# Release of the raw weight ring in the streamed column-pair product: matmul order inside the direct and seven-product quads, and the load waits on the sync engine

A Trainium2 kernel in raw Bass, reviewed for correctness before it was run.

## The reference

~~~python
import math
import jax, jax.numpy as jnp
from jax import lax
import numpy as np
D_MODEL = 4096
BATCH = 1
SEQ = 256
DEPTH = 1
MLA_HEADS = 16
Q_LORA_RANK = 1024
KV_LORA_RANK = 512
QK_NOPE_DIM = 128
QK_ROPE_DIM = 64
QK_HEAD_DIM = QK_NOPE_DIM + QK_ROPE_DIM
V_HEAD_DIM = 128
MLA_WIDTH = MLA_HEADS * V_HEAD_DIM
ROPE_THETA = 10000.0
Q_BLOCK = 128
DIL_GROUPS = ((128, 1), (512, 4), (2048, 16))
N_DIL_GROUPS = 3
DSWA_HEADS_PER_GROUP = 8
DSWA_HEADS = N_DIL_GROUPS * DSWA_HEADS_PER_GROUP
DSWA_HEAD_DIM = 128
DSWA_QKV_WIDTH = DSWA_HEADS * DSWA_HEAD_DIM
DSWA_WIDTH = DSWA_HEADS_PER_GROUP * DSWA_HEAD_DIM
REL_BUCKETS = 32
REL_MAX_DISTANCE = 1024
DEEPNORM_ALPHA = (2.0 * DEPTH) ** 0.25
DEEPNORM_BETA = (8.0 * DEPTH) ** -0.25
LN_EPS = 1e-5
RMS_EPS = 1e-6
NEG_INF = -1e30
IN_SPLITS = (
    Q_LORA_RANK,
    KV_LORA_RANK + QK_ROPE_DIM,
    DSWA_QKV_WIDTH,
    DSWA_QKV_WIDTH,
    DSWA_QKV_WIDTH,
    MLA_WIDTH,
    DSWA_WIDTH,
    D_MODEL,
    D_MODEL,
)
IN_WIDTH = sum(IN_SPLITS)
IN_OFFSETS = tuple(int(v) for v in np.cumsum(IN_SPLITS)[:-1])
DSWA_V_START = IN_OFFSETS[3]
DSWA_V_END = IN_OFFSETS[4]
kernel_name = "hybrid_mla_dilated_window_encoder_layer"
def layer_norm(x, g, b):
    xf = x.astype(jnp.float32)
    mu = jnp.mean(xf, axis=-1, keepdims=True)
    xc = xf - mu
    var = jnp.mean(xc * xc, axis=-1, keepdims=True)
    return (xc * lax.rsqrt(var + LN_EPS) * g.astype(jnp.float32) + b.astype(jnp.float32)).astype(x.dtype)
def rms_norm(x, g):
    xf = x.astype(jnp.float32)
    y = xf * lax.rsqrt(jnp.mean(xf * xf, axis=-1, keepdims=True) + RMS_EPS)
    return (y * g.astype(jnp.float32)).astype(x.dtype)
def rope(t, cos, sin):
    half = t.shape[-1] // 2
    t1 = t[..., :half].astype(jnp.float32)
    t2 = t[..., half:].astype(jnp.float32)
    return jnp.concatenate([t1 * cos - t2 * sin, t2 * cos + t1 * sin], axis=-1).astype(t.dtype)
def t5_bucket(rel):
    nb = REL_BUCKETS // 2
    max_exact = nb // 2
    n = jnp.abs(rel)
    nf = jnp.maximum(n, 1).astype(jnp.float32)
    large = max_exact + (jnp.log(nf / max_exact) / math.log(REL_MAX_DISTANCE / max_exact)
                         * (nb - max_exact)).astype(jnp.int32)
    large = jnp.minimum(large, nb - 1)
    return jnp.where(rel > 0, nb, 0) + jnp.where(n < max_exact, n, large)
def mla_attention(q_a, kv_a, q_a_norm_g, w_q_b, kv_a_norm_g, w_kv_b):
    B, S, _ = q_a.shape
    q = (rms_norm(q_a, q_a_norm_g) @ w_q_b).reshape(B, S, MLA_HEADS, QK_HEAD_DIM)
    q_nope, q_pe = q[..., :QK_NOPE_DIM], q[..., QK_NOPE_DIM:]
    c_kv, k_pe = kv_a[..., :KV_LORA_RANK], kv_a[..., KV_LORA_RANK:]
    kv = (rms_norm(c_kv, kv_a_norm_g) @ w_kv_b).reshape(B, S, MLA_HEADS, QK_NOPE_DIM + V_HEAD_DIM)
    k_nope, v = kv[..., :QK_NOPE_DIM], kv[..., QK_NOPE_DIM:]
    pos = jnp.arange(S, dtype=jnp.float32)
    inv_freq = 1.0 / (ROPE_THETA ** (jnp.arange(0, QK_ROPE_DIM, 2, dtype=jnp.float32) / QK_ROPE_DIM))
    ang = pos[:, None] * inv_freq[None, :]
    cos, sin = jnp.cos(ang), jnp.sin(ang)
    q_pe = rope(q_pe, cos[None, :, None, :], sin[None, :, None, :])
    k_pe = rope(k_pe, cos[None], sin[None])
    scale = QK_HEAD_DIM ** -0.5
    n_blk = S // Q_BLOCK
    def to_blocks(t):
        return jnp.moveaxis(t.reshape(B, n_blk, Q_BLOCK, t.shape[2], t.shape[3]), 1, 0)
    def attend(blk):
        qn_b, qp_b = blk
        s = (jnp.einsum('bqhd,bkhd->bhqk', qn_b, k_nope)
             + jnp.einsum('bqhd,bkd->bhqk', qp_b, k_pe)).astype(jnp.float32) * scale
        p = jax.nn.softmax(s, axis=-1)
        return jnp.einsum('bhqk,bkhd->bqhd', p.astype(v.dtype), v)
    o = lax.map(attend, (to_blocks(q_nope), to_blocks(q_pe)))
    return jnp.moveaxis(o, 0, 1).reshape(B, S, MLA_WIDTH)
def dilated_band_attention(q, k, v, bias_tab, window, dil):
    B, S, H, Dh = q.shape
    half = window // (2 * dil)
    L = -(-S // (half * dil)) * half
    nb = L // half
    Sp = L * dil
    pad = ((0, 0), (0, Sp - S), (0, 0), (0, 0))
    def to_res(t):
        return jnp.pad(t, pad).reshape(B, L, dil, H, Dh).transpose(0, 2, 1, 3, 4)
    def band(t):
        widths = [(0, 0), (0, 0), (half, half)] + [(0, 0)] * (t.ndim - 3)
        tb = jnp.pad(t, widths).reshape(t.shape[:2] + (nb + 2, half) + t.shape[3:])
        return jnp.concatenate([tb[:, :, :-2], tb[:, :, 1:-1], tb[:, :, 2:]], axis=3)
    qr = to_res(q).reshape(B, dil, nb, half, H, Dh)
    kb = band(to_res(k))
    vb = band(to_res(v))
    valid = (jnp.arange(Sp) < S).reshape(L, dil).T[None]
    kvalid = band(valid)
    steps = jnp.arange(3 * half)[None, :] - half - jnp.arange(half)[:, None]
    in_band = jnp.abs(steps) <= half
    bias = jnp.transpose(bias_tab[t5_bucket(steps * dil)], (2, 0, 1)).astype(jnp.float32)
    s = jnp.einsum('brnqhd,brnkhd->brnhqk', qr, kb).astype(jnp.float32) * (Dh ** -0.5) + bias
    mask = in_band & kvalid[:, :, :, None, None, :]
    s = jnp.where(mask, s, NEG_INF)
    m = jnp.max(s, axis=-1, keepdims=True)
    p = jnp.exp(s - m)
    den = jnp.sum(p, axis=-1, keepdims=True)
    o = jnp.einsum('brnhqk,brnkhd->brnqhd', (p / den).astype(v.dtype), vb)
    lse = (m + jnp.log(den))[..., 0]
    o = o.reshape(B, dil, L, H, Dh).transpose(0, 2, 1, 3, 4).reshape(B, Sp, H, Dh)[:, :S]
    lse = lse.transpose(0, 1, 2, 4, 3).reshape(B, dil, L, H).transpose(0, 2, 1, 3).reshape(B, Sp, H)[:, :S]
    return o, lse
def dilated_mixture(dq, dk, dv, rel_bias):
    B, S, _ = dq.shape
    q = dq.reshape(B, S, DSWA_HEADS, DSWA_HEAD_DIM)
    k = dk.reshape(B, S, DSWA_HEADS, DSWA_HEAD_DIM)
    v = dv.reshape(B, S, DSWA_HEADS, DSWA_HEAD_DIM)
    outs, lses = [], []
    for g, (window, dil) in enumerate(DIL_GROUPS):
        hs = slice(g * DSWA_HEADS_PER_GROUP, (g + 1) * DSWA_HEADS_PER_GROUP)
        o, lse = dilated_band_attention(q[:, :, hs], k[:, :, hs], v[:, :, hs], rel_bias[:, hs], window, dil)
        outs.append(o)
        lses.append(lse)
    w = jax.nn.softmax(jnp.stack(lses, axis=0), axis=0)
    mix = jnp.sum(w[..., None] * jnp.stack(outs, axis=0).astype(jnp.float32), axis=0)
    return mix.astype(dq.dtype).reshape(B, S, DSWA_WIDTH)
def setup_inputs(seed: int = 0) -> dict:
    key = jax.random.key(seed)
    ks = jax.random.split(key, 16)
    f32 = jnp.float32
    x = jax.random.normal(ks[0], (BATCH, SEQ, D_MODEL), f32)
    emb_ln_g = 1.0 + 0.02 * jax.random.normal(ks[1], (D_MODEL,), f32)
    emb_ln_b = 0.02 * jax.random.normal(ks[2], (D_MODEL,), f32)
    rel_bias = 0.5 * jax.random.normal(ks[3], (REL_BUCKETS, DSWA_HEADS), f32)
    col_scale = jnp.ones((IN_WIDTH,), f32).at[DSWA_V_START:DSWA_V_END].set(DEEPNORM_BETA)
    w_in = jax.random.normal(ks[4], (DEPTH, D_MODEL, IN_WIDTH), f32) * (D_MODEL ** -0.5) * col_scale
    q_a_norm_g = 1.0 + 0.02 * jax.random.normal(ks[5], (DEPTH, Q_LORA_RANK), f32)
    w_q_b = jax.random.normal(ks[6], (DEPTH, Q_LORA_RANK, MLA_HEADS * QK_HEAD_DIM), f32) * (Q_LORA_RANK ** -0.5)
    kv_a_norm_g = 1.0 + 0.02 * jax.random.normal(ks[7], (DEPTH, KV_LORA_RANK), f32)
    kv_col_scale = jnp.tile(jnp.concatenate([jnp.ones((QK_NOPE_DIM,), f32),
                                             jnp.full((V_HEAD_DIM,), DEEPNORM_BETA, f32)]), MLA_HEADS)
    w_kv_b = (jax.random.normal(ks[8], (DEPTH, KV_LORA_RANK, MLA_HEADS * (QK_NOPE_DIM + V_HEAD_DIM)), f32)
              * (KV_LORA_RANK ** -0.5) * kv_col_scale)
    w_o_mla = jax.random.normal(ks[9], (DEPTH, MLA_WIDTH, D_MODEL), f32) * (MLA_WIDTH ** -0.5) * DEEPNORM_BETA
    w_o_dswa = jax.random.normal(ks[10], (DEPTH, DSWA_WIDTH, D_MODEL), f32) * (DSWA_WIDTH ** -0.5) * DEEPNORM_BETA
    w_out = jax.random.normal(ks[11], (DEPTH, D_MODEL, D_MODEL), f32) * (D_MODEL ** -0.5) * DEEPNORM_BETA
    ln_g = 1.0 + 0.02 * jax.random.normal(ks[12], (DEPTH, D_MODEL), f32)
    ln_b = 0.02 * jax.random.normal(ks[13], (DEPTH, D_MODEL), f32)
    return {"x": x, "emb_ln_g": emb_ln_g, "emb_ln_b": emb_ln_b, "rel_bias": rel_bias,
            "w_in": w_in, "q_a_norm_g": q_a_norm_g, "w_q_b": w_q_b, "kv_a_norm_g": kv_a_norm_g,
            "w_kv_b": w_kv_b, "w_o_mla": w_o_mla, "w_o_dswa": w_o_dswa, "w_out": w_out,
            "ln_g": ln_g, "ln_b": ln_b}
def reference(x, emb_ln_g, emb_ln_b, rel_bias, w_in, q_a_norm_g, w_q_b, kv_a_norm_g,
              w_kv_b, w_o_mla, w_o_dswa, w_out, ln_g, ln_b):
    h = layer_norm(x, emb_ln_g, emb_ln_b)
    for l in range(DEPTH):
        proj = h @ w_in[l]
        q_a, kv_a, dq, dk, dv, g_mla, g_dswa, r_mla, r_dswa = jnp.split(proj, IN_OFFSETS, axis=-1)
        a = mla_attention(q_a, kv_a, q_a_norm_g[l], w_q_b[l], kv_a_norm_g[l], w_kv_b[l])
        y_mla = (a * jax.nn.silu(g_mla)) @ w_o_mla[l]
        b = dilated_mixture(dq, dk, dv, rel_bias)
        y_dswa = (b * jax.nn.silu(g_dswa)) @ w_o_dswa[l]
        merged = jax.nn.sigmoid(r_mla) * y_mla + jax.nn.sigmoid(r_dswa) * y_dswa
        out = merged @ w_out[l]
        h = layer_norm(DEEPNORM_ALPHA * h + out, ln_g[l], ln_b[l])
    return h
_drawn_inputs = setup_inputs
def setup_inputs(seed=0):
    import zlib
    import numpy as np
    out = dict(_drawn_inputs(seed))
    spreads = {}
    factors = {'emb_ln_g': 2.775,
     'emb_ln_b': 2.823,
     'rel_bias': 8.0,
     'w_in': 4.713,
     'q_a_norm_g': 8.0,
     'w_q_b': 8.0,
     'kv_a_norm_g': 8.0,
     'w_kv_b': 7.679,
     'w_o_mla': 8.0,
     'w_o_dswa': 7.627,
     'w_out': 5.752,
     'ln_g': 2.875,
     'ln_b': 2.879}
    for name, (base, spread) in spreads.items():
        noise = np.random.default_rng([zlib.crc32(name.encode()), seed]).standard_normal(out[name].shape)
        drawn = base * np.exp(spread * noise) if base else spread * noise
        out[name] = __import__('jax').numpy.asarray(drawn.astype(out[name].dtype))
    for name, factor in factors.items():
        out[name] = (out[name] * factor).astype(out[name].dtype)
    return out
~~~

## The kernel before

This version passed the check below.

Parts that the change does not touch are left out, as marked.

~~~python
import numpy as np
from contextlib import ExitStack, contextmanager
import concourse.bass as bass
from concourse import mybir
F32 = mybir.dt.float32
F32R = mybir.dt.float32r
ALU = mybir.AluOpType
ACT = mybir.ActivationFunctionType
AX = mybir.AxisListType
P = 128
D = 4096
SEQ = 256
TT = SEQ // P
Q_RANK, KV_RANK = 1024, 512
MLA_HEADS, NOPE, ROPE, HD = 16, 128, 64, 128
QHD = NOPE + ROPE
MLA_W = MLA_HEADS * HD
GROUPS = ((128, 1), (512, 4), (2048, 16))
NG, GH = len(GROUPS), 8
DS_W = GH * HD
QKV_W = NG * DS_W
BUCKETS, MAX_DIST = 32, 1024
ALPHA = 2.0 ** 0.25
LN_EPS, RMS_EPS, NEG = 1e-5, 1e-6, -1e30
MLA_SCALE, DS_SCALE = QHD ** -0.5, HD ** -0.5
COL_QA = 0
COL_KVA = COL_QA + Q_RANK
COL_DQ = COL_KVA + KV_RANK + ROPE
COL_DK = COL_DQ + QKV_W
COL_DV = COL_DK + QKV_W
COL_GM = COL_DV + QKV_W
COL_GD = COL_GM + MLA_W
COL_RM = COL_GD + DS_W
COL_RD = COL_RM + D
RES, LEN = TT, P
NDR, NDL = 2 * RES - 1, 2 * LEN - 1
ROWLEN = NDR * NDL
PITCH = 768
CW = 512
RING = 4
XPARTS = D // CW
AHEAD = 3
Z_CUTS = (0, 2, 4, 8, 16, 24, 32)
WARM = 3
KT = D // P
QUAD = CW // HD
UNIT_Q = 2 * QHD
KV_PAIRS, OTHER_PAIRS, GATE_PAIRS = 6, 2, 7
PAIRS = KV_PAIRS + OTHER_PAIRS + GATE_PAIRS
QUADS = KT // 2
BLOCK_COLS = [COL_DK + CW * n for n in range(2 * KV_PAIRS)] + [COL_GM + CW, COL_GM + 2 * CW, COL_GM + 3 * CW, COL_RD + 7 * CW] \
    + [COL_RM + CW + CW * n for n in range(2 * GATE_PAIRS)]
K_BLOCK, V_BLOCK, GM_BLOCK = 0, KV_PAIRS, 2 * KV_PAIRS
RM_BLOCK = GM_BLOCK + 2 * OTHER_PAIRS
RD_BLOCKS = [RM_BLOCK + GATE_PAIRS + n for n in range(GATE_PAIRS)] + [GM_BLOCK + 3]
SEVEN = tuple(range(2, QUADS - 1, 2))
NQ = PAIRS * QUADS
RAWS, HIS = 4, 3
def is_seven(g):
    return g % QUADS in SEVEN
def hi_buffer(g):
    return 0 if g == 0 else (g + 1) % HIS
def sevens_before(g):
    return sum(is_seven(n) for n in range(g))
def splits_before(g):
    return g + sevens_before(g)
def pair_loads(p):
    return [(0, 2, BLOCK_COLS[2 * p])] if BLOCK_COLS[2 * p + 1] == BLOCK_COLS[2 * p] + CW else \
        [(i, 1, BLOCK_COLS[2 * p + i]) for i in range(2)]
def quad_arrivals(g):
    return 16 * sum(len(pair_loads(n // QUADS)) for n in range(g % RAWS, g + 1, RAWS))
def gated_pieces(p):
    if p < KV_PAIRS + OTHER_PAIRS - 1:
# ... lines 74 to 86 left out
def bucket_table():
# ... lines 88 to 95 left out
    table[b, np.arange(rel.size)] = 1.0
    for g, (window, dil) in enumerate(GROUPS):
        ok = (n % dil == 0) & (n <= window // 2)
        table[BUCKETS + g] = np.where(ok, 0.0, NEG)
# ... lines 100 to 155 left out
SECTIONS, NSLOTS, NCHUNKS = sections()
SEC = {s.name: s for s in SECTIONS}
# ... lines 158 to 166 left out
def slots_of(section):
    n = 0
    for ci, c in enumerate(section.chunks):
        for j in range(c.slots):
            yield c, ci, j, n
# ... lines 172 to 187 left out
VECTOR_STEPS = {"mla": 3, "dswa": 36, "out": 8}
POOL_STEPS = {"mla": 2}
T_STEPS = (("qa0", 6), ("qa0", 10), ("qa0", 14), ("kva0", 4), ("kva0", 8), ("kva0", 12), ("kva1", 12))
LAST_BLOCKS = D // CW
LAST_STORES = tuple((t, first, n) for t in range(TT) for first, n in ((0, 1), (1, 2), (3, 2), (5, 2), (7, 1)))
ROWS_LO = 32
ROWS = ROWS_LO + 3
def z_piece_of(k):
    return [n for n, end in enumerate(Z_CUTS[1:]) if k < end][0]
def bias_dmas(head):
    return TT if head < QUAD else 1
def bias_arrivals(head):
    return 16 * sum(bias_dmas(n) for n in range(head + 1) if n % 2 == head % 2)
def program(nc, x, emb_g, emb_b, rel_bias, w_in, qa_g, w_qb, kva_g, w_kvb, w_om, w_od, w_out, ln_g, ln_b, out):
# ... lines 202 to 205 left out
    blocks_d = nc.dram_tensor("pair_blocks", (2 * PAIRS, P, TT, CW), F32).ap()
    bias_rows_d = nc.dram_tensor("bias_rows", (NG * GH, PITCH), F32).ap()
    with ExitStack() as ctx:
        K = 1024
        base = (nc.sbuf_base + 31) // 32 * 32
        OPER = base
        RINGS = OPER + 64 * K
        R_A = RINGS + 48 * K
        R_B = R_A + 32 * K
        R_C = R_B + 16 * K
        SMALL = R_C + 32 * K
        def sb(name, at_, shape, dt=F32):
            return nc.alloc_sbuf_tensor_at(name, shape, dt, offset=at_).ap()
        oper_hi = sb("oper_hi", OPER, [P, KT, SEQ], F32R)
        oper_lo = sb("oper_lo", OPER + 32 * K, [P, KT, SEQ], F32R)
        w_raw = sb("w_raw", RINGS, [P, RING, 2 * CW])
        w_hi = sb("w_hi", RINGS + 16 * K, [P, RING, 2 * CW], F32R)
# ... lines 223 to 229 left out
        relb = sb("relb", R_B + 8 * K, [BUCKETS + NG, NG * GH])
        t_hi = sb("t_hi", R_A, [P, len(SEVEN), 4, P], F32R)
        t_lo = sb("t_lo", R_A + 14 * K, [P, len(SEVEN), 4, P], F32R)
        h_pair = sb("h_pair", R_A + 28 * K, [P, 2, SEQ])
        t_val = sb("t_val", R_A + 30 * K, [P, 4, P])
        q_raw = [sb(f"q_raw{n}", at_, [P, 4, CW]) for n, at_ in enumerate((R_B, R_B + 8 * K, RINGS + 32 * K, RINGS + 40 * K))]
        q_low = [sb(f"q_low{n}", at_, [P, 4, CW], F32R) for n, at_ in enumerate((R_B, R_B + 8 * K, RINGS + 32 * K, RINGS + 40 * K))]
        q_hi = [sb(f"q_hi{n}", at_, [P, 7, CW], F32R) for n, at_ in enumerate((R_C, RINGS, RINGS + 14 * K))]
        q_sum = [sb(f"q_sum{n}", R_C + 32 * K + 3328 + n * 6 * K, [P, 3, CW]) for n in range(2)]
        q_sum_low = [sb(f"q_sum_low{n}", R_C + 32 * K + 3328 + n * 6 * K, [P, 3, CW], F32R) for n in range(2)]
# ... lines 240 to 268 left out
        NV = 2 * KT + Q_RANK // P + KV_RANK // P
# ... lines 270 to 277 left out
        TAIL = o + 3328
# ... lines 279 to 306 left out
        acc = [ctx.enter_context(nc.psum_tensor(f"acc{n}", [P, TT, CW], F32)) for n in range(2)]
        BK = [ctx.enter_context(nc.psum_tensor(f"bank{n}", [P, CW], F32)) for n in range(4)]
        bA, bB, bC, bD = BK
        def sem(name):
            return ctx.enter_context(nc.semaphore(name))
# ... lines 312 to 334 left out
        (r_sig, merged, mT_ps, m_hi, m_lo, h_done, ln_zeroed, ln_raw_loaded, ln_hi, ln_lo,
         last_ps, last_taken, shift_ready, shift_ps, shift_rows_ready, offsets_ps, y_done, stored) = (
            sem(n) for n in ("r_sig", "merged", "mT_ps", "m_hi", "m_lo", "h_done",
                             "ln_zeroed", "ln_raw_loaded", "ln_hi", "ln_lo", "last_ps", "last_taken", "shift_ready", "shift_ps",
                             "shift_rows_ready", "offsets_ps", "y_done", "stored"))
        q_loaded = [sem(f"q_loaded{n}") for n in range(RAWS)]
        (t_step, t_made, t_hi_ready, t_lo_ready, sum_step, sums_ready, q_hi_ready, q_lo_ready, quad_done, p1_out, u_done, c_done,
         c_gated, blocks_stored, fourth_stored, raw_free, sig_m_loaded, sig_d_loaded) = (
            sem(n) for n in ("t_step", "t_made", "t_hi_ready", "t_lo_ready", "sum_step", "sums_ready", "q_hi_ready", "q_lo_ready",
                             "quad_done", "p1_out", "u_done", "c_done", "c_gated", "blocks_stored", "fourth_stored", "raw_free",
                             "sig_m_loaded", "sig_d_loaded"))
        emb_loaded, x_again, ln_g_loaded = ([sem(f"{name}{n}") for n in range(2)] for name in ("emb_loaded", "x_again", "ln_g_loaded"))
        x_rows = x[0].rearrange("(p t) d -> p t d", t=TT)
        out_rows = out[0].rearrange("(p t) d -> p t d", t=TT)
        weights = {"in": w_in[0], "qb": w_qb[0], "kvb": w_kvb[0], "om": w_om[0], "od": w_od[0], "out": w_out[0]}
        left = {"h": (oper_hi, oper_lo), "qa": (qa_hi, qa_lo), "kva": (kva_hi, kva_lo), "am": (am_hi, am_lo),
                "b": (b_hi, b_lo)}
        block = ctx.enter_context(nc.Block())
        def tok(t):
            return slice(t * P, (t + 1) * P)
        def offsets(t, n):
            return (acc[0][:, 0, :], acc[0][:, 1, :], bA[:, :], bB[:, :], bC[:, :], acc[1][:, 0, :], acc[1][:, 1, :])[(t * LAST_BLOCKS + n) % 7]
        def store(engine, t, first, n):
            cols = slice(first * CW, (first + n) * CW)
            engine.wait_ge(y_done, t * LAST_BLOCKS + first + n)
            engine.dma_start(out_rows[:, t, cols], resid[:, t, cols]).then_inc(stored, 16)
        side_banks = [b[:, :] for b in BK]
        acc_banks = [acc[n][:, t, :] for n in range(2) for t in range(TT)]
        def direct_banks(p):
            return side_banks if p % 2 == 0 else acc_banks
        def mixed_banks(p):
            return direct_banks(p + 1)
        def slot_index(section, i, n):
            return at(i, section.per_slot, section.slot0 + n)
        def chunk_index(section, i, ci):
            return at(i, section.per_chunk, section.chunk0 + ci)
        def wait_slot_done(engine, section, i, n):
            engine.wait_ge(slot_done, at(i, section.per_slot, section.slot0 + n + 1))
        def wait_before_rewrite(engine, semaphore, section, i, n):
            if i is not None or section.slot0 + n >= RING:
                engine.wait_ge(semaphore, at(i, section.per_slot, section.slot0 + n - RING + 1))
        def merge_block(i, c):
            return 0 if i is not None else {"yd6": 6, "yd_last": 7}[c.side]
        def merged_tiles(i, c, j):
            return bass.ds(i * 4 + 2 * (j - 2), 2) if i is not None else slice(4 * merge_block(i, c) + 2 * (j - 2), 4 * merge_block(i, c) + 2 * (j - 1))
        def chunk_ahead(si, n):
            s = SECTIONS[si]
            if n < s.per_slot:
                return [c for c, ci, j, m in slots_of(s) if m == n][0]
            if si + 1 == len(SECTIONS) or s.name == "start":
                return None
            c = SECTIONS[si + 1].chunks[0]
            assert s.turns is None or (c.kt, c.width) == (s.chunks[0].kt, s.chunks[0].width)
            return c
        @block.sync
        def _(sp):
            for n in range(XPARTS):
                cols = slice(n * D // XPARTS, (n + 1) * D // XPARTS)
                sp.dma_start(x_sb[:, :, cols], x_rows[:, :, cols]).then_inc(x_loaded[n], 16)
            sp.wait_ge(x_loaded[XPARTS - 4], 16)
            def quad_loads():
                for g in range(NQ):
                    p, q = g // QUADS, g % QUADS
                    if g == 0:
                        sp.wait_ge(rows_stored, 16)
                    elif g in (2, 3):
                        sp.wait_ge(slot_done, SEC["start"].per_slot - (2 if g == 2 else 0))
                    elif g >= RAWS and is_seven(g - RAWS):
                        sp.wait_ge(raw_free, sevens_before(g - RAWS) + 1)
                    elif g >= RAWS:
                        sp.wait_ge(quad_done, g - RAWS + 1)
                    for i, n, col in pair_loads(p):
                        rows = w_in[0][2 * q * P:(2 * q + 2) * P, col:col + n * CW]
                        sp.dma_start(q_raw[g % RAWS].rearrange("p (a i) n -> p a (i n)", a=2)[:, :, i * CW:(i + n) * CW],
                                     rows.rearrange("(a p) n -> p a n", p=P)).then_inc(q_loaded[g % RAWS], 16)
                sp.wait_ge(quad_done, NQ - 2)
            for s in SECTIONS:
                if s.name == "gates":
                    quad_loads()
                with turns(nc, sp, s) as i:
                    first = [c.col if i is None else sp.snap(i * c.per + c.col) for c in s.chunks]
                    bare = [m for c, _, j, m in slots_of(s) if i is not None and j == 0 and c.col == 0]
                    for c, ci, j, n in slots_of(s):
                        if n not in bare:
                            wait_before_rewrite(sp, w_lo_ready, s, i, n + 1 if n + 1 in bare else n)
                        if s.name == "gates" and n == 3:
                            sp.wait_ge(quad_done, NQ - 1)
                        rows = weights[c.w][j * c.kt * P:(j + 1) * c.kt * P]
                        cols = rows[:, bass.ds(first[ci], c.width)]
                        ring = w_raw[:, n % RING, 0:c.kt * c.width].rearrange("p (a n) -> p a n", a=c.kt)
                        sp.dma_start(ring, cols.rearrange("(a p) n -> p a n", p=P)).then_inc(w_loaded[n % RING], 16)
            for piece in LAST_STORES[0::2]:
                store(sp, *piece)
            sp.wait_ge(stored, 16 * len(LAST_STORES))
        @block.tensor
        def _(pe):
            def product(s, i, c, ci, j, n):
                if j == 0 and (i is not None or s.chunk0 + ci >= 2):
                    pe.wait_ge(acc_free, at(i, s.per_chunk, s.chunk0 + ci - 1))
                pe.wait_ge(w_lo_ready, at(i, s.per_slot, s.slot0 + n + 1))
                hi, lo = left[c.left]
                result = acc[(s.chunk0 + ci) % 2]
                for a in range(c.kt):
                    k = j * c.kt + a
                    first, last = k == 0, k == c.slots * c.kt - 1
                    wh = w_hi[:, n % RING, a * c.width:(a + 1) * c.width]
                    wl = w_lo[:, n % RING, a * c.width:(a + 1) * c.width]
                    for t in range(TT):
                        y = result[:, t, 0:c.width]
                        pe.matmul(y, hi[:, k, tok(t)], wh, start=first, stop=False)
                        pe.matmul(y, hi[:, k, tok(t)], wl, start=False, stop=False)
                        ins = pe.matmul(y, lo[:, k, tok(t)], wh, start=False, stop=last)
                ins.then_inc(slot_done, 1)
            def three(y, hi, lo, wh, wl, start, stop):
                pe.matmul(y, hi, wh, start=start, stop=False)
                pe.matmul(y, hi, wl, start=False, stop=False)
                return pe.matmul(y, lo, wh, start=False, stop=stop)
            def direct_quad(p, q):
                g = p * QUADS + q
                raw_lo, hi = q_low[g % RAWS], q_hi[hi_buffer(g)]
                banks = direct_banks(p)
                pe.wait_ge(q_lo_ready, splits_before(g + 1))
                for i in range(2):
                    for t in range(TT):
                        if q == 0 and p:
                            if i == 0 and t == 0:
                                pe.wait_ge(p1_out, p)
                            else:
                                pe.wait_ge(u_done, 4 * (p - 1) + (1 if i == 0 else 2 if t == 0 else 4))
                        for a in range(2):
                            k = 2 * q + a
                            ins = three(banks[2 * i + t], oper_hi[:, k, tok(t)], oper_lo[:, k, tok(t)], hi[:, 2 * a + i, :],
                                        raw_lo[:, 2 * a + i, :], q == 0 and a == 0, q == QUADS - 1 and a == 1)
                ins.then_inc(quad_done, 1)
            def seven_quad(p, q):
                g, n = p * QUADS + q, SEVEN.index(q)
                raw_lo, hi = q_low[g % RAWS], q_hi[hi_buffer(g)]
                sum_lo = q_sum_low[sevens_before(g) % 2]
                first, last = n == 0, n == len(SEVEN) - 1
                p2, p3, p4, x = direct_banks(p)
                p1, p6, p7, p5 = mixed_banks(p)
                if p == 0 and first:
                    pe.wait_ge(acc_free, 4)
                    pe.wait_ge(t_lo_ready, len(SEVEN))
                elif first:
                    pe.wait_ge(c_done, 4 * p)
                k1, k2 = 2 * q, 2 * q + 1
                pe.wait_ge(q_lo_ready, splits_before(g) + 1)
                three(p1, oper_hi[:, k1, tok(0)], oper_lo[:, k1, tok(0)], hi[:, 0, :], raw_lo[:, 0, :], first, last)
                three(p3, oper_hi[:, k2, tok(1)], oper_lo[:, k2, tok(1)], hi[:, 1, :], raw_lo[:, 1, :], False, False)
                three(p2, oper_hi[:, k2, tok(0)], oper_lo[:, k2, tok(0)], hi[:, 2, :], raw_lo[:, 2, :], False, False)
                three(p4, t_hi[:, n, 3, :], t_lo[:, n, 3, :], hi[:, 3, :], raw_lo[:, 3, :], False, False).then_inc(raw_free, 1)
                pe.wait_ge(q_lo_ready, splits_before(g) + 2)
                three(p5, t_hi[:, n, 0, :], t_lo[:, n, 0, :], hi[:, 4, :], sum_lo[:, 0, :], first, last)
                three(p7, t_hi[:, n, 1, :], t_lo[:, n, 1, :], hi[:, 5, :], sum_lo[:, 1, :], first, last)
                three(p6, t_hi[:, n, 2, :], t_lo[:, n, 2, :], hi[:, 6, :], sum_lo[:, 2, :], first, last).then_inc(quad_done, 1)
            def column_pairs():
                pe.wait_ge(nT_val, KV_RANK // P)
                pe.wait_ge(kpe_lo_ready, 1)
                for p in range(PAIRS):
                    for q in range(QUADS):
                        if q in SEVEN:
                            seven_quad(p, q)
                        else:
                            direct_quad(p, q)
                pe.wait_ge(p1_out, PAIRS)
                pe.wait_ge(u_done, 4 * PAIRS)
            def last_slots(s, j0):
                for t in range(TT):
                    for j in range(j0, KT // 2):
                        if t == 0:
                            pe.wait_ge(w_lo_ready, s.slot0 + j + 1)
                        for a in range(2):
                            k, y = 2 * j + a, acc[1][:, t, :]
                            wh = w_hi[:, j % RING, a * CW:(a + 1) * CW]
                            wl = w_lo[:, j % RING, a * CW:(a + 1) * CW]
                            pe.matmul(y, oper_hi[:, k, tok(t)], wh, start=False, stop=False)
                            pe.matmul(y, oper_hi[:, k, tok(t)], wl, start=False, stop=False)
                            ins = pe.matmul(y, oper_lo[:, k, tok(t)], wh, start=False, stop=k == KT - 1)
                    ins.then_inc(last_ps, 1)
            def hT_pair(b):
                pe.wait_ge(z_ready, TT * (z_piece_of(2 * b + 1) + 1))
                if b >= 4:
                    pe.wait_ge(hT_val, 2 * (b - 4) + 2)
                for a in range(2):
                    k = 2 * b + a
                    for t in range(TT):
                        ins = pe.transpose(BK[b % 4][:, a * SEQ + t * P:a * SEQ + (t + 1) * P],
                                           x_sb[:, t, k * P:(k + 1) * P], ident)
                ins.then_inc(hT_ps, 1)
            def first_product(j, c):
                if j == 0:
                    hT_pair(0)
                    hT_pair(1)
                pe.wait_ge(hT_hi, 2 * j + 2)
                pe.wait_ge(w_lo_ready, j + 1)
                wh, wl = ([w[:, j % RING, a * CW:(a + 1) * CW] for a in range(2)] for w in (w_hi, w_lo))
                for a in range(2):
                    for t in range(TT):
                        y, k = acc[0][:, t, :], 2 * j + a
                        pe.matmul(y, oper_hi[:, k, tok(t)], wh[a], start=k == 0, stop=False)
                        pe.matmul(y, oper_hi[:, k, tok(t)], wl[a], start=False, stop=False)
                if j + 2 < KT // 2:
                    hT_pair(j + 2)
                pe.wait_ge(hT_lo, 2 * j + 2)
                for a in range(2):
                    for t in range(TT):
                        y, k = acc[0][:, t, :], 2 * j + a
                        ins = pe.matmul(y, oper_lo[:, k, tok(t)], wh[a], start=False, stop=k == KT - 1)
                ins.then_inc(slot_done, 1)
            def bias_rows():
# ... lines 546 to 561 left out
            def mla_side(step, unit1, head1, chunks):
# ... lines 563 to 577 left out
                elif step == 3:
                    pe.wait_ge(qk_lo_ready, unit1)
                    for hh, bank in ((0, bD), (1, bA)):
                        for t in range(TT):
                            y = bank[:, t * SEQ:(t + 1) * SEQ]
                            pe.matmul(y, qn_hi[:, hh, tok(t)], kn_hi[:, hh, :], start=True, stop=False)
                            pe.matmul(y, qn_hi[:, hh, tok(t)], kn_lo[:, hh, :], start=False, stop=False)
                            pe.matmul(y, qn_lo[:, hh, tok(t)], kn_hi[:, hh, :], start=False, stop=False)
                            pe.matmul(y, qp_hi[:, hh, tok(t)], kpeT[:, :], start=False, stop=False)
                            ins = pe.matmul(y, qp_lo[:, hh, tok(t)], kpeT[:, :], start=False, stop=True)
                        ins.then_inc(scores, 1)
                elif step == 5:
# ... lines 590 to 596 left out
                elif step == 6:
                    for hh, ready in ((0, probsT0), (1, probsT1)):
                        pe.wait_ge(ready, unit1)
                        for t in range(TT):
                            for kt in range(TT):
                                ins = pe.matmul(bD[:, (2 * hh + t) * HD:(2 * hh + t + 1) * HD], probsT[:, hh, kt, tok(t)],
                                                v_sb[:, kt, hh, :], start=kt == 0, stop=kt == TT - 1)
                    ins.then_inc(o_ps, 1)
# ... lines 605 to 610 left out
            def heads_T(g, i, free):
                pe.wait_ge(acc_free, free)
                pe.wait_ge(dk_loaded, at(i, 16 * NG, 16 * (g + 1)))
                for n, (src, bank) in enumerate(((dk_sb, bA), (dk_sb, bB), (a_sb, bC), (a_sb, bD))):
                    for hh in range(2):
                        for t in range(TT):
# ... lines 617 to 620 left out
            def att(g, i, j, free):
# ... lines 622 to 625 left out
                for h in range(QUAD):
                    if j == 3 * h + 3:
# ... lines 628 to 631 left out
                        for t in range(TT):
                            keys = dkT[:, h, :] if g == 0 else dkT[:, h, tok(t)]
                            ins = pe.matmul(bank[:, t * kw:(t + 1) * kw], dqT[:, h, tok(t)], keys, start=True, stop=True)
                        ins.then_inc(dscores, 1)
                    if j == 3 * h + 5:
# ... lines 637 to 653 left out
            def side(s, i, c, ci, j):
                if c.side == "qa0" and j == 2:
                    bias_rows()
                elif c.side == "kva1":
# ... lines 658 to 663 left out
                    if j == 8:
                        pe.wait_ge(kpe_roped, 1)
                        for t in range(TT):
                            ins = pe.transpose(bC[0:ROPE, tok(t)], kva_sb[:, t, KV_RANK:KV_RANK + ROPE], ident)
                        ins.then_inc(kpe_ps, 1)
                elif c.side == "qa1":
# ... lines 670 to 728 left out
            def shift_to_rows(t):
                pe.wait_ge(shift_ready, t + 1)
                pe.transpose(bD[0:ROWS, tok(t)], shift_cols[:, t, 0:ROWS], ident).then_inc(shift_ps, 1)
            def offset_block(t, n):
                e = t * LAST_BLOCKS + n
# ... lines 734 to 738 left out
                elif e >= 7:
                    pe.wait_ge(y_done, e - 6)
                pe.matmul(offsets(t, n), shift_rows[:, tok(t)], ln_rows_sb[:, n * CW:(n + 1) * CW],
                          start=True, stop=True).then_inc(offsets_ps, 1)
            shift_to_rows(0)
# ... lines 744 to 750 left out
        def _(act):
# ... lines 752 to 778 left out
            def t_high(n):
                act.wait_ge(t_made, n + 1)
                act.activation(t_hi[:, n, :, :], t_val[:, :, :], ACT.Copy).then_inc(t_hi_ready, 1)
            def quad_high(g):
                r, h = g % RAWS, hi_buffer(g)
                if g >= HIS:
                    act.wait_ge(quad_done, g - HIS + 1)
                elif g == 1:
                    act.wait_ge(w_lo_ready, SEC["start"].per_slot)
                    act.wait_ge(slot_done, SEC["start"].per_slot - 1)
                elif g == 2:
                    act.wait_ge(quad_done, 1)
                if is_seven(g):
                    act.wait_ge(sums_ready, sevens_before(g) + 1)
                else:
                    act.wait_ge(q_loaded[r], quad_arrivals(g))
                act.activation(q_hi[h][:, 0:4, :], q_raw[r][:, :, :], ACT.Copy).then_inc(q_hi_ready, 1)
                if is_seven(g):
                    act.activation(q_hi[h][:, 4:7, :], q_sum[sevens_before(g) % 2][:, :, :], ACT.Copy).then_inc(q_hi_ready, 1)
            def first_product_out(p):
                act.wait_ge(quad_done, p * QUADS + QUADS - 1)
                if p:
                    act.wait_ge(fourth_stored, 16 * p)
# ... lines 802 to 808 left out
            def column_pairs():
                for g in range(NQ):
                    p, q = g // QUADS, g % QUADS
                    if p and q == 1:
                        first_product_out(p - 1)
# ... lines 814 to 816 left out
                first_product_out(PAIRS - 1)
                act.wait_ge(quad_done, NQ - 1)
                for n in range(AHEAD):
                    split_hi(SEC["gates"], None, SEC["gates"].chunks[0], n)
# ... lines 821 to 854 left out
            def att(g, i, j):
                kw = SEQ if g == 0 else P
                if j == 2:
                    for n, (dst, bank) in enumerate(((dkT, bA), (dqT, bC))):
                        act.wait_ge(dT_ps, at(i, 4 * NG, 4 * g + 2 * n + 1))
                        act.activation(dst[:, 0:2, :], bank[:, :].rearrange("p (a b) -> p a b", a=2), ACT.Copy).then_inc(dTA_ready, 1)
# ... lines 861 to 873 left out
            def side(s, i, c, ci, j, n):
# ... lines 875 to 930 left out
                elif c.side in ("yd", "yd6", "yd_last") and j in (2, 3):
                    act.wait_ge(mT_ps, at(i, 2, 2 * merge_block(i, c) + j - 1))
                    act.activation(oper_hi[:, merged_tiles(i, c, j), :], BK[j - 2][:, :].rearrange("p (a b) -> p a b", a=2),
                                   ACT.Copy).then_inc(m_hi, 1)
                elif c.side == "fin6" and j in (6, 8, 10, 12):
# ... lines 936 to 952 left out
            act.dma_start(bucket_sb[:, :], bucket_c).then_inc(bias_in, 16)
            for si, s in enumerate(SECTIONS):
                if s.name == "gates":
                    column_pairs()
# ... lines 957 to 963 left out
            for t in range(TT):
                act.wait_ge(var_ready, 4 + t)
                act.activation(stat[:, 2 + t:3 + t], stat[:, t:t + 1], ACT.Sqrt).then_inc(sqrt_ready, 1)
                act.wait_ge(shift_ps, t + 1)
                act.activation(shift_rows[:, tok(t)], bD[0:ROWS, tok(t)], ACT.Copy).then_inc(shift_rows_ready, 1)
            for piece in LAST_STORES[1::2]:
                store(act, *piece)
        @block.vector
        def _(dve):
# ... lines 973 to 998 left out
            def hT_pair(b):
                k, v = 2 * b, h_val[:, 2 * b % 4:2 * b % 4 + 2, :]
                dve.wait_ge(hT_val, k + 2)
                dve.tensor_copy(oper_hi[:, k:k + 2, :], v).then_inc(hT_hi, 2)
                dve.wait_ge(hT_hi, k + 2)
                dve.tensor_tensor(oper_lo[:, k:k + 2, :], v, oper_hi[:, k:k + 2, :].bitcast(F32), ALU.subtract).then_inc(hT_lo, 2)
            def evacuate(s, i, n, pieces):
                wait_slot_done(dve, s, i, n - 1)
# ... lines 1007 to 1009 left out
            def t_values(n):
                k = 2 * SEVEN[n]
                count = 4 * n
                if n == 0:
                    dve.wait_ge(hT_lo, KT)
                dve.tensor_tensor(h_pair[:, :, :], oper_hi[:, k:k + 2, :].bitcast(F32), oper_lo[:, k:k + 2, :].bitcast(F32),
                                  ALU.add).then_inc(t_step, 1)
                b11, b12, b21, b22 = (h_pair[:, a, tok(t)] for a in range(2) for t in range(TT))
                t1, t3, t2, t4 = (t_val[:, m, :] for m in range(4))
                dve.wait_ge(t_step, count + 1)
# ... lines 1020 to 1026 left out
            def t_low(n):
                dve.wait_ge(t_hi_ready, n + 1)
                dve.tensor_tensor(t_lo[:, n, :, :], t_val[:, :, :], t_hi[:, n, :, :].bitcast(F32), ALU.subtract).then_inc(t_lo_ready, 1)
            def quad_sums(g):
                r, m = g % RAWS, sevens_before(g)
                raw, out_ = q_raw[r], q_sum[m % 2]
                dve.wait_ge(q_loaded[r], quad_arrivals(g))
                if m >= 2:
                    before = [n for n in range(g) if is_seven(n)][-2]
                    dve.wait_ge(quad_done, before + 1)
                a21 = raw[:, 1:2, :].broadcast_to([P, 2, CW])
                dve.tensor_tensor(out_[:, 0:2, :], a21, raw[:, 3::-3, :], ALU.add).then_inc(sum_step, 1)
# ... lines 1039 to 1042 left out
            def quad_low(g):
                r, h = g % RAWS, hi_buffer(g)
                dve.wait_ge(q_hi_ready, splits_before(g) + 1)
                dve.tensor_tensor(q_low[r], q_raw[r], q_hi[h][:, 0:4, :].bitcast(F32), ALU.subtract).then_inc(q_lo_ready, 1)
                if is_seven(g):
                    m = sevens_before(g) % 2
                    dve.wait_ge(q_hi_ready, splits_before(g) + 2)
                    dve.tensor_tensor(q_sum_low[m], q_sum[m], q_hi[h][:, 4:7, :].bitcast(F32), ALU.subtract).then_inc(q_lo_ready, 1)
            def mixed_out(p):
                p1, p6, p7, p5 = mixed_banks(p)
                c0, c1, c2, c3 = c_sb
                dve.wait_ge(p1_out, p + 1)
# ... lines 1055 to 1060 left out
            def direct_out(p):
                p2, p3, p4, x = direct_banks(p)
                c0, c1, c2, c3 = c_sb
                dve.wait_ge(quad_done, (p + 1) * QUADS)
                dve.wait_ge(u_done, 4 * (p + 1))
                dve.tensor_tensor(c3, x, c3, ALU.subtract).then_inc(c_done, 1)
                dve.tensor_tensor(c2, p4, c2, ALU.subtract).then_inc(c_done, 1)
                dve.tensor_tensor(c0, p2, c0, ALU.add).then_inc(c_done, 1)
                dve.tensor_tensor(c1, p3, c1, ALU.add).then_inc(c_done, 1)
            def column_pairs():
                for g in range(NQ):
# ... lines 1072 to 1090 left out
            def scale_latent(src, width, event, part):
# ... lines 1092 to 1096 left out
                else:
                    for t in range(TT):
                        ins = dve.tensor_scalar(src[:, t, 0:width], src[:, t, 0:width], stat[:, 6 + t:7 + t], None, ALU.mult)
                    ins.then_inc(normed, 1)
            def norm_split(hi, lo, b, event):
                for a in range(2):
                    k, v = 2 * b + a, n_val[:, (2 * event + a) % 4, :]
                    dve.wait_ge(nT_val, 2 * event + a + 1)
                    dve.tensor_copy(hi[:, k, :], v).then_inc(nT_hi, 1)
                    dve.wait_ge(nT_hi, 2 * event + a + 1)
                    dve.tensor_tensor(lo[:, k, :], v, hi[:, k, :].bitcast(F32), ALU.subtract).then_inc(nT_lo, 1)
            def silu(dst, src, sigmoids):
                dve.wait_ge(gate_sig, sigmoids)
# ... lines 1110 to 1191 left out
            def side(s, i, c, ci, j, n):
# ... lines 1193 to 1270 left out
                elif c.side in ("yd", "yd6", "yd_last"):
# ... lines 1272 to 1277 left out
                    if j in (2, 3):
                        k = merged_tiles(i, c, j)
                        dve.wait_ge(m_hi, at(i, 2, 2 * merge_block(i, c) + j - 1))
                        dve.tensor_tensor(oper_lo[:, k, :], BK[j - 2][:, :].rearrange("p (a b) -> p a b", a=2),
                                          oper_hi[:, k, :].bitcast(F32), ALU.subtract).then_inc(m_lo, 1)
                    if c.side == "yd_last" and j in (8, 10):
                        rows_again(None, 0, (j - 8) // 2)
# ... lines 1285 to 1426 left out
            def last_root(t):
# ... lines 1428 to 1445 left out
                steps.wait()
                dve.tensor_tensor(lo, shift, hi, ALU.subtract).then_inc(shift_ready, 1)
                cols = slice(last * CW, D)
                dve.wait_ge(ln_g_loaded[last % 2], 16 * (last // 2 + 1))
                steps.done(dve.tensor_tensor(resid[:, t, cols], resid[:, t, cols], ln_g_row[:, cols], ALU.mult))
            def finish(t, n):
# ... lines 1452 to 1466 left out
        def _(pool):
# ... lines 1468 to 1510 left out
            pool.wait_ge(blocks_stored, 32 * PAIRS)
            pool.wait_ge(quad_done, NQ)
            for k in range(3):
                pool.dma_start(gm_sb[:, :, (k + 1) * CW:(k + 2) * CW], blocks_d[GM_BLOCK + k]).then_inc(gm_loaded, 16)
# ... lines 1515 to 1557 left out
            for n in range(D // CW):
                cols = slice(n * CW, (n + 1) * CW)
                pool.wait_ge(slot_done, first + (KT // 2) * n)
                if n >= 2:
                    pool.wait_ge(h_done, n - 1)
                pool.dma_start(resid[:, :, cols], x_rows[:, :, cols]).then_inc(x_again[n % 2], 16)
                for row, vec in enumerate((emb_g, emb_b)):
                    pool.dma_start(emb_rows[n % 2][:, row, :], vec[cols].rearrange("(a n) -> a n", a=1).broadcast_to([P, CW])
                                   ).then_inc(emb_loaded[n % 2], 16)
                pool.wait_ge(slot_done, first + (KT // 2) * n + 3)
                pool.dma_start(ln_g_row[:, cols], ln_g[0:1, cols].broadcast_to([P, CW])).then_inc(ln_g_loaded[n % 2], 16)
                if n == 2:
# ... lines 1570 to 1573 left out
def kernel(x, emb_ln_g, emb_ln_b, rel_bias, w_in, q_a_norm_g, w_q_b, kv_a_norm_g, w_kv_b, w_o_mla, w_o_dswa, w_out,
# ... lines 1575 to 1582 left out
    for name, value in given.items():
        a = np.ascontiguousarray(value)
        arrays[f"in_{name}"] = a
        args.append(nc.dram_tensor(f"in_{name}", a.shape, mybir.dt.from_np(a.dtype), kind="ExternalInput").ap())
    out = nc.dram_tensor("out_h", (1, SEQ, D), F32, kind="ExternalOutput").ap()
# ... lines 1588 to 1590 left out
~~~

## The change

The column pairs stream weight quads through four raw buffers. Each buffer also holds the low halves once the vector engine has split them in place. The change puts every matmul that reads a low half at the front of a quad and signals `raw_free` right after them, so the next load into that buffer can start while the high-half products still run. The first quad of each pair keeps its old order, because its matmuls wait bank by bank for evacuation, and still frees its buffer through `quad_done`. The sync engine's waits are recounted to match.

~~~diff
--- before.py
+++ after.py
@@ -398,12 +398,12 @@
                     if g == 0:
                         sp.wait_ge(rows_stored, 16)
                     elif g in (2, 3):
                         sp.wait_ge(slot_done, SEC["start"].per_slot - (2 if g == 2 else 0))
-                    elif g >= RAWS and is_seven(g - RAWS):
-                        sp.wait_ge(raw_free, sevens_before(g - RAWS) + 1)
+                    elif g >= RAWS and (g - RAWS) % QUADS == 0:
+                        sp.wait_ge(quad_done, g - RAWS + 1)
                     elif g >= RAWS:
-                        sp.wait_ge(quad_done, g - RAWS + 1)
+                        sp.wait_ge(raw_free, g - RAWS - (g - RAWS) // QUADS)
                     for i, n, col in pair_loads(p):
                         rows = w_in[0][2 * q * P:(2 * q + 2) * P, col:col + n * CW]
                         sp.dma_start(q_raw[g % RAWS].rearrange("p (a i) n -> p a (i n)", a=2)[:, :, i * CW:(i + n) * CW],
                                      rows.rearrange("(a p) n -> p a n", p=P)).then_inc(q_loaded[g % RAWS], 16)
@@ -453,8 +453,19 @@
                 g = p * QUADS + q
                 raw_lo, hi = q_low[g % RAWS], q_hi[hi_buffer(g)]
                 banks = direct_banks(p)
                 pe.wait_ge(q_lo_ready, splits_before(g + 1))
+                if q:
+                    parts = [(i, t, a) for i in range(2) for t in range(TT) for a in range(2)]
+                    for i, t, a in parts:
+                        ins = pe.matmul(banks[2 * i + t], oper_hi[:, 2 * q + a, tok(t)], raw_lo[:, 2 * a + i, :], start=False, stop=False)
+                    ins.then_inc(raw_free, 1)
+                    for i, t, a in parts:
+                        y, k = banks[2 * i + t], 2 * q + a
+                        pe.matmul(y, oper_hi[:, k, tok(t)], hi[:, 2 * a + i, :], start=False, stop=False)
+                        ins = pe.matmul(y, oper_lo[:, k, tok(t)], hi[:, 2 * a + i, :], start=False, stop=q == QUADS - 1 and a == 1)
+                    ins.then_inc(quad_done, 1)
+                    return
                 for i in range(2):
                     for t in range(TT):
                         if q == 0 and p:
                             if i == 0 and t == 0:
@@ -463,9 +474,9 @@
                                 pe.wait_ge(u_done, 4 * (p - 1) + (1 if i == 0 else 2 if t == 0 else 4))
                         for a in range(2):
                             k = 2 * q + a
                             ins = three(banks[2 * i + t], oper_hi[:, k, tok(t)], oper_lo[:, k, tok(t)], hi[:, 2 * a + i, :],
-                                        raw_lo[:, 2 * a + i, :], q == 0 and a == 0, q == QUADS - 1 and a == 1)
+                                        raw_lo[:, 2 * a + i, :], a == 0, False)
                 ins.then_inc(quad_done, 1)
             def seven_quad(p, q):
                 g, n = p * QUADS + q, SEVEN.index(q)
                 raw_lo, hi = q_low[g % RAWS], q_hi[hi_buffer(g)]
@@ -479,12 +490,16 @@
                 elif first:
                     pe.wait_ge(c_done, 4 * p)
                 k1, k2 = 2 * q, 2 * q + 1
                 pe.wait_ge(q_lo_ready, splits_before(g) + 1)
-                three(p1, oper_hi[:, k1, tok(0)], oper_lo[:, k1, tok(0)], hi[:, 0, :], raw_lo[:, 0, :], first, last)
-                three(p3, oper_hi[:, k2, tok(1)], oper_lo[:, k2, tok(1)], hi[:, 1, :], raw_lo[:, 1, :], False, False)
-                three(p2, oper_hi[:, k2, tok(0)], oper_lo[:, k2, tok(0)], hi[:, 2, :], raw_lo[:, 2, :], False, False)
-                three(p4, t_hi[:, n, 3, :], t_lo[:, n, 3, :], hi[:, 3, :], raw_lo[:, 3, :], False, False).then_inc(raw_free, 1)
+                four = ((p1, oper_hi[:, k1, tok(0)], oper_lo[:, k1, tok(0)]), (p3, oper_hi[:, k2, tok(1)], oper_lo[:, k2, tok(1)]),
+                        (p2, oper_hi[:, k2, tok(0)], oper_lo[:, k2, tok(0)]), (p4, t_hi[:, n, 3, :], t_lo[:, n, 3, :]))
+                for m, (y, b_hi_, b_lo_) in enumerate(four):
+                    ins = pe.matmul(y, b_hi_, raw_lo[:, m, :], start=m == 0 and first, stop=False)
+                ins.then_inc(raw_free, 1)
+                for m, (y, b_hi_, b_lo_) in enumerate(four):
+                    pe.matmul(y, b_hi_, hi[:, m, :], start=False, stop=False)
+                    pe.matmul(y, b_lo_, hi[:, m, :], start=False, stop=m == 0 and last)
                 pe.wait_ge(q_lo_ready, splits_before(g) + 2)
                 three(p5, t_hi[:, n, 0, :], t_lo[:, n, 0, :], hi[:, 4, :], sum_lo[:, 0, :], first, last)
                 three(p7, t_hi[:, n, 1, :], t_lo[:, n, 1, :], hi[:, 5, :], sum_lo[:, 1, :], first, last)
                 three(p6, t_hi[:, n, 2, :], t_lo[:, n, 2, :], hi[:, 6, :], sum_lo[:, 2, :], first, last).then_inc(quad_done, 1)
~~~

## The check

The check is the build for the chip, then a run in the instruction-level simulator with its race detector on. The run must end, and the outputs must be finite and agree with the reference within bounds. The ways it can end:

A. it passes
B. a data race: two accesses to the same memory (SBUF, PSUM or DRAM) that nothing orders, a PSUM bank conflict among them
C. a semaphore race: a wait that different increments can meet, or an increment or clear that is not ordered with a wait and can change what the wait sees
D. deadlock or hang: instructions wait on each other for ever, whether the build finds the cycle, the simulator stops, or the run times out
E. NaN or inf turns up in an output or on the way
F. wrong values: finite, but they differ from the reference by more than the check allows
G. a read of memory that was never written or still holds another tile's data, or an access out of bounds
H. the build refuses the kernel: no space, an operand or instruction that the hardware rules do not allow, or a check of the builder such as low-precision accumulation
I. the chip stops the program with an error

## The review, before the run

**Count of `raw_free`.** It now rises once in every quad with `q != 0`, in `direct_quad` (`if q:`) and in `seven_quad`.
- Through quad n, with n not a multiple of 16, the count is (n+1) − (n//16+1) = n − n//16. That is exactly `g - RAWS - (g - RAWS) // QUADS` for n = g−4.
- g=5 waits for 1 (quad 1). g=6 waits for 2 (quad 2, a seven).
- g=19 waits for 15 (quad 15). g=21 waits for 17−1 = 16 (quads 1..15 and 17).
- When n is a multiple of 16 (g=4, 20, 36…), the wait is `quad_done >= n+1`, and that quad still increments `quad_done`.
- Only PE increments `raw_free`, in program order, so no other increment can meet a wait.

**Reuse of `q_raw` / `q_low`, which share memory.** In quad g the last PE reader of `raw_lo` is the last matmul of the first loop, which carries `raw_free`. The second loops read only `hi`, and the p5–p7 products read `hi` and `sum_lo`. PE completes matmuls in order, so the increment covers the earlier readers.

The other readers are covered through the chain. ACT reads raw in `quad_high`, then DVE waits `q_hi_ready` and writes `q_low`, then PE waits `q_lo_ready`. In a seven, ACT also waits `sums_ready`, so the DVE sums have finished reading raw. The next DMA is therefore behind every access. Safe.

**`q_loaded[r]`.** The DMA for g+4 is issued only after PE has seen quad g's split. That follows the ACT wait and, for sevens, the DVE wait on `quad_arrivals(g)`. A later arrival cannot satisfy an older wait.

**Ordering the old wait may have supplied to others.**
- `q_hi` has three buffers and its own wait, `quad_done, g - HIS + 1`.
- `q_sum` has two buffers and waits `quad_done, before + 1`.
- Neither leaned on the load being late. DVE, through `q_hi_ready`, already knows quad g−3 is done, which is more than the old load wait gave.
- `q_hi` lies at R_C, RINGS and RINGS+14K, each 14K. The raw buffers lie at R_B, R_B+8K, RINGS+32K and RINGS+40K. An early load does not overlap high halves still in use.

**End of the stream.** `sp.wait_ge(quad_done, NQ - 2)` remains. With NQ=240, quad 237 used `q_hi[1]` at RINGS, where gate slots 0–2 land. Slot 3 crosses into `q_hi[2]` (quad 238) and waits NQ−1. Unchanged and correct.

**PSUM start and stop.**
- Direct q=0 starts each of its four banks at `a == 0`, once per bank. `q == 0` is implied because `if q:` returns earlier.
- For q>0 all starts are False on banks already open.
- At q=15 the stop falls on the low-left matmul with a=1, the last write to that bank.
- In the sevens, the first write to p1 is now the `raw_lo` matmul with m=0, and it carries `first`. Its stop sits on the last m=0 matmul. p2, p3 and p4 were opened at q=0.
- Each bank holds one 512-column group, so no start clears another group's bits.

**Bank handover.** The `p1_out` and `u_done` waits stay in the q=0 path, which opens all four banks before q=1. The `c_done` wait stays ahead of the first seven. Every `quad_done` evacuation threshold is the same, since each quad still increments it once.

**Deadlock.** Every replaced wait is satisfied no later than before. `raw_free` comes ahead of `quad_done` in the same quad, and in a seven it does not need the sum split. No new cycle appears.

**Products and numerics.** A direct quad still issues 8 + 16 = 24 matmuls, with the same (i,t,a) pairings. The m-th left operands in `four` match the old calls. Only the fp32 summation order moves.

**Least trust.** A wait on `raw_free` in the omitted DVE, ACT or Pool code that still counted only sevens would now pass early. The ring's only loader is `quad_loads`, and the visible consumers use other semaphores, so this is unlikely.

Chances: A 94%, B 2%, C 1%, D 1%, E 0.3%, F 1%, G 0.3%, H 0.3%, I 0.1%.

Forecast: A.

## The result

The version passed the check. It also gave the right result on a Trainium2 chip.

## An earlier try

An earlier version of this change failed with a data race:

~~~text
RaceCondition: Single-core race (core 0)
WRITE(q_raw0_65) without proper synchronization with prior op READ(q_low0_69) which is PE instruction #856, but this WRITE is only synchronized with PE instructions through #848. The current op is SDMA packets on HWDGE queue of SP (qSPDynamicHW) engines 0,1,2,3,4,5,6,7,8,9,10,11,12,13,14,15 (#76 on engine 0).
Prior Instruction I-2955 :  PE Matmult out=[dt.float32@bank1_set:[[512, 128], [1, 512]]] in=[dt.float32r@q_low0_69_set:[[2048, 128], [1, 512]], dt.float32r@oper_hi_49_set+128:[[8192, 128], [1, 128]]] start_tensor_calc=False stop_tensor_calc=False tile_size=(128, 128) tile_position=(0, 0) 
Current Instruction I-289 :  SP DMACopy wait:S[raw_free]>=1 out=[dt.float32@q_raw0_65_set:[[2048, 128], [1024, 2], [1, 1024]]] in=[dt.float32@in_w_in_set+22614592:[[22080, 128], [2826240, 2], [1, 1024]]] queue=qSPDynamicHW mode=Copy oob_is_err=True cce_op=AluOpType.bypass single_packet=False ant_dge_precooked=True  update:S[q_loaded0]+=16
~~~

From that version to this one:

~~~diff
--- before.py
+++ after.py
@@ -393,20 +393,22 @@
                 sp.dma_start(x_sb[:, :, cols], x_rows[:, :, cols]).then_inc(x_loaded[n], 16)
             sp.wait_ge(x_loaded[XPARTS - 4], 16)
             def quad_loads():
                 for g in range(NQ):
                     p, q = g // QUADS, g % QUADS
                     if g == 0:
                         sp.wait_ge(rows_stored, 16)
                     elif g in (2, 3):
                         sp.wait_ge(slot_done, SEC["start"].per_slot - (2 if g == 2 else 0))
+                    elif g >= RAWS and (g - RAWS) % QUADS == 0:
+                        sp.wait_ge(quad_done, g - RAWS + 1)
                     elif g >= RAWS:
-                        sp.wait_ge(raw_free, g - RAWS + 1)
+                        sp.wait_ge(raw_free, g - RAWS - (g - RAWS) // QUADS)
                     for i, n, col in pair_loads(p):
                         rows = w_in[0][2 * q * P:(2 * q + 2) * P, col:col + n * CW]
                         sp.dma_start(q_raw[g % RAWS].rearrange("p (a i) n -> p a (i n)", a=2)[:, :, i * CW:(i + n) * CW],
                                      rows.rearrange("(a p) n -> p a n", p=P)).then_inc(q_loaded[g % RAWS], 16)
                 sp.wait_ge(quad_done, NQ - 2)
             for s in SECTIONS:
                 if s.name == "gates":
                     quad_loads()
                 with turns(nc, sp, s) as i:
@@ -469,19 +471,18 @@
                             if i == 0 and t == 0:
                                 pe.wait_ge(p1_out, p)
                             else:
                                 pe.wait_ge(u_done, 4 * (p - 1) + (1 if i == 0 else 2 if t == 0 else 4))
                         for a in range(2):
                             k = 2 * q + a
                             ins = three(banks[2 * i + t], oper_hi[:, k, tok(t)], oper_lo[:, k, tok(t)], hi[:, 2 * a + i, :],
                                         raw_lo[:, 2 * a + i, :], a == 0, False)
                 ins.then_inc(quad_done, 1)
-                pe.sem_inc(raw_free, 1)
             def seven_quad(p, q):
                 g, n = p * QUADS + q, SEVEN.index(q)
                 raw_lo, hi = q_low[g % RAWS], q_hi[hi_buffer(g)]
                 sum_lo = q_sum_low[sevens_before(g) % 2]
                 first, last = n == 0, n == len(SEVEN) - 1
                 p2, p3, p4, x = direct_banks(p)
                 p1, p6, p7, p5 = mixed_banks(p)
                 if p == 0 and first:
                     pe.wait_ge(acc_free, 4)
~~~

## Which parts matter

Each of these was run through the same check:

- the change without its part at lines 402 to 405 (from `elif g >= RAWS and is_seven(g - RAWS):`) of the kernel before: failed with a data race ("RaceCondition: Single-core race (core 0) / WRITE(q_raw2_67) without proper synchronization with prior op READ(q_low2_71) which is PE instruction #897, but this WRITE is only synchronized with PE instructions through #896. The current op is SDMA packets on HWDGE queue of SP (qSPDynamicHW) engines 0,1,2,3,4,5,6,7,8,9,10,11,12,13,14,15 (#78 on engine 0). / Prior Instruction I-3000 :  PE Matmult wait:S[q_lo_ready]>=3 out=[dt.float32@acc0_set:[[1024, 128], [1, 512]]] in=[dt.float32r@q_low2_71_set:[[2048, 128], [1, 512]], dt.float32r@oper_hi_49_set+1024:[[8192")
- the change without its part at lines 483 to 486 (from `three(p1, oper_hi[:, k1, tok(0)], oper_lo[:, k1, tok(0)], hi[:, 0, :],`) of the kernel before: passed the check

## Why

The change moves the release point of a four-deep ring. `q_raw[r]` and `q_low[r]` sit at the same addresses, so a new load overwrites the low halves that PE reads. Safety needs two things: the increment must prove that the last matmul that reads the low halves is complete (here it comes from that matmul or from a later one), and the count must name the right quad.

**The increment rides on a matmul.** In `direct_quad` with `q != 0`, the first loop issues eight matmuls on `raw_lo` and ends in `ins.then_inc(raw_free, 1)`. In `seven_quad` the first loop issues four and ends the same way. Of the weight buffers, the loops after them read only `hi`. The PSUM page of the Trainium skill states that matmuls complete in program order, so the last one covers the others.

The earlier try shows how little it takes to lose this. It freed the first quad with a separate `pe.sem_inc(raw_free, 1)` after the matmuls. The failing load waits `raw_free]>=1`, which under that version's `g - RAWS + 1` is g=4, and it writes `q_raw0`.

The report says the write is synchronized only through PE #848, while the reader is #856. Quad 0 issues 24 matmuls. The read of `q_low0` offset 0 with `oper_hi` offset 128 is k=0, t=1, the eighth of them. So quad 0 starts at #849, and the standalone increment covered none of its matmuls. The same page warns that a sequencer-only increment waits for dispatch and not for completion.

This version drops that increment. It frees quads with q=0 through `quad_done`, which is attached to their last matmul.

**The count.** Quads 0, 16, 32 and so on give no `raw_free`. Through quad n, for other n, the count is n − n//16, which is what `g - RAWS - (g - RAWS) // QUADS` asks for. g=5 asks for 1 and g=19 for 15. g=20 goes by `quad_done >= 17`, and g=21 asks for 16.

The run that kept the old sync waits shows the slip. There g=6 waits `sevens_before(2) + 1` = 1. Quad 1 now supplies that 1, before quad 2 has read its buffer. Quad 0 is #849 to #872 and quad 1 is #873 to #896, so the reported reader #897 is the first matmul of quad 2. Its `q_lo_ready]>=3` and `oper_hi` offset 1024 (k=4) agree. Coverage through #896 fits the wait at g=5, which was `quad_done >= 2`.

Keeping the new waits but dropping the `direct_quad` part was not run. By the count, only sevens would increment, so the fourth increment would come from quad 8. The load for g=8 asks for 4, and quad 8 needs that load, so it would hang.

**The seven-product order is not needed for correctness.** The run without it passed: the old code also gave one `raw_free` per seven, after all its reads of `raw_lo`. What the reorder adds is an earlier release.

**PSUM.** Moving a low product to the front moves the start flag. p1 takes it with `start=m == 0 and first`. p2, p3 and p4 were opened in the first quad with `a == 0`. Had the flag stayed on the high product of p1, it would have discarded the low product already there (not run).

**Other readers of the ring.** ACT reads raw before `q_hi_ready`. DVE waits on that before it writes `q_low`, and PE waits on `q_lo_ready`. For sevens, ACT also waits on `sums_ready`.

The runs do not show whether the change gains time. They also do not test the `direct_quad` part or the start flags on their own.

## On a chip

The version gave the right result on a Trainium2 chip, so what a simulator pass left open was answered for the run made there. A correct run does not by itself prove an order at every timing. For that the ring rests on the detector's pass and on matmuls completing in program order, which the PSUM page of the Trainium skill states.

## The review in hindsight

The forecast was right. The deciding steps were the count "That is exactly `g - RAWS - (g - RAWS) // QUADS` for n = g−4", and the finding that the last low reader "is the last matmul of the first loop, which carries `raw_free`". The two failing runs break exactly these points: one had a wait that counted only sevens, the other an increment not carried by a matmul.

The review tied the release to an attached increment but did not say why the attachment matters. The earlier try shows that a separate increment after the first quad's matmuls is reported as a race.

The place it trusted least was a wait in the omitted code that still counts only sevens. That was the right kind of fault to look for: the run with the old sync waits is that same fault in visible code. The pass shows no such wait that the check could catch.

## What to carry to other kernels

When a semaphore starts to count more events, recount every wait on it: a wait left on the old count can be met early by the new increments, and here that was a race on the first affected trip. Attach the release to the last engine instruction that reads the buffer, and check that readers on other engines are ordered before it. A standalone increment placed after the matmuls did not cover them in the race detector, and the PSUM page of the Trainium skill says it is no completion signal. If some trips do not increment, subtract them in the wait and give those trips a semaphore that they do raise, at or after their last read.
